# A change to a kernel

A Trainium2 kernel in raw Bass. Each change is traced through the code before it is run; then its result is given, and at the end why.

## The inputs

From the reference program:

~~~python
D_MODEL = 1024
BATCH = 1
SEQ = 512
DEPTH = 2
DEC_BATCH = 8
DEC_SEQ = 1
PAST_LEN = 2048
PAGE_SIZE = 128
N_META = 16
N_MIXERS = 2
N_ATTN_LAYERS = (DEPTH + 1) // 2
N_SSD_LAYERS = DEPTH // 2
N_HEADS = 16
HEAD_DIM = D_MODEL // N_HEADS
N_KV_HEADS = 4
N_IDX_HEADS = 8
IDX_DIM = 64
TOPK_MAX = 256
Q_BLOCK = 128
Q_DIM = N_HEADS * HEAD_DIM
KV_DIM = N_KV_HEADS * HEAD_DIM
QI_DIM = N_IDX_HEADS * IDX_DIM
ATTN_IN_DIM = Q_DIM + 2 * KV_DIM + QI_DIM + IDX_DIM + N_IDX_HEADS
D_INNER = 2 * D_MODEL
SSD_HEAD_DIM = 64
SSD_HEADS = D_INNER // SSD_HEAD_DIM
SSD_GROUPS = 4
HEADS_PER_GROUP = SSD_HEADS // SSD_GROUPS
D_STATE = 128
CONV_W = 4
CONV_DIM = D_INNER + 2 * SSD_GROUPS * D_STATE
SSD_IN_DIM = D_INNER + CONV_DIM + SSD_HEADS
CHUNK = 128
FFN_HIDDEN = 2816
EPS = 1e-6
kernel_name = 'dsa_ssd_macaron_meta_hybrid_step'
~~~

The reference program's inputs, by name, type and shape:

~~~text
x_prompt: float32 [1, 512, 1024]
x_sample: float32 [8, 1, 1024]
cache_k: float32 [1, 161, 128, 4, 64]
cache_v: float32 [1, 161, 128, 4, 64]
cache_kidx: float32 [1, 161, 128, 64]
page_table: int32 [8, 16]
state_ssm: float32 [1, 8, 32, 64, 128]
state_conv: float32 [1, 8, 3, 3072]
meta_tokens: float32 [16, 1024]
norm_ffn_a: float32 [2, 1024]
w_ffn_a_in: float32 [2, 1024, 5632]
w_ffn_a_out: float32 [2, 2816, 1024]
norm_mix: float32 [2, 1024]
norm_ffn_b: float32 [2, 1024]
w_ffn_b_in: float32 [2, 1024, 5632]
w_ffn_b_out: float32 [2, 2816, 1024]
w_attn_in: float32 [1, 1024, 2120]
q_norm: float32 [1, 64]
k_norm: float32 [1, 64]
kidx_norm: float32 [1, 64]
w_attn_out: float32 [1, 1024, 1024]
w_ssd_in: float32 [1, 1024, 5152]
conv_w: float32 [1, 4, 3072]
conv_b: float32 [1, 3072]
dt_bias: float32 [1, 32]
a_log: float32 [1, 32]
d_skip: float32 [1, 32]
gate_norm: float32 [1, 2048]
w_ssd_out: float32 [1, 2048, 1024]
~~~

## The kernel

This version passes the check below. Parts that the changes do not touch are left out, as marked.

~~~python
from contextlib import ExitStack
import numpy as np
import concourse.bass as bass
from concourse import mybir
F32 = mybir.dt.float32
F32R = mybir.dt.float32r
BF16 = mybir.dt.bfloat16
I32 = mybir.dt.int32
U32 = mybir.dt.uint32
ALU = mybir.AluOpType
ACT = mybir.ActivationFunctionType
AX = mybir.AxisListType
ds = bass.ds
P = 128
D = 1024
DT = D // P
META, SEQ, S = 16, 512, 8
T = META + SEQ
N = T + S
H = N // 2
# ... lines 21 to 23 left out
NH, NKV, REP, HD = 16, 4, 4, 64
# ... lines 25 to 34 left out
DI = 2048
ZT, XT, BT, CT = 16, 16, 4, 4
CVT = XT + BT + CT
SH, SG = 32, 4
# ... lines 39 to 42 left out
BLK = 16
CREDIT = 2
NORM_AT = 6
SECTIONS = []
# ... lines 47 to 49 left out
    for g, kt in enumerate(GROUPS):
# ... lines 51 to 60 left out
BASE = {name: base for name, base, _ in SECTIONS}
COUNT = {name: count for name, _, count in SECTIONS}
# ... lines 63 to 67 left out
        self.eng, self.sem, self.n, self.at = eng, sem, 0, 0
    def link(self, ins):
        ins.then_inc(self.sem, 1)
        self.n += 1
        self.eng.wait_ge(self.sem, self.n + self.at)
# ... lines 73 to 79 left out
        self.at = i * per
# ... lines 81 to 84 left out
        self.at = 0
def build(nc, I, O, upto=99):
    ctx = ExitStack()
    def sb(name, shape, dt=F32, where=None):
        return (where or ctx).enter_context(nc.sbuf_tensor(name, shape, dt))
    def sem(name):
        return ctx.enter_context(nc.semaphore(name))
    acc = ctx.enter_context(nc.psum_tensor("acc", [P, 8, 512], F32))
    xT = sb("xT", [P, DT, N])
    raw = sb("raw", [P, 2, BLK * P])
    wh, wl = sb("wh", [P, 2, BLK * P], F32R), sb("wl", [P, 2, BLK * P], F32R)
    scr = sb("scr", [P, 4, N])
    silu_a, hid = scr[:, 0:2], scr[:, 2:4]
    sq, ssum, rstd = sb("sq", [P, N]), sb("ssum", [P, N]), sb("rstd", [P, N])
# ... lines 99 to 105 left out
    w_loaded = [sem("w_loaded0"), sem("w_loaded1")]
    wh_ready, wl_ready = sem("wh_ready"), sem("wl_ready")
    chunk_done = sem("chunk_done")
    epilogue_done = sem("epilogue_done")
# ... lines 110 to 112 left out
    ssum_ready, norm_sum_done, std_ready = sem("ssum_ready"), sem("norm_sum_done"), sem("std_ready")
    x_squared, sq_ready = sem("x_squared"), sem("sq_ready")
    xh_ready, xl_ready = sem("xh_ready"), sem("xl_ready")
    gate_in_ready, hid_ready = sem("gate_in_ready"), sem("hid_ready")
    dve_chain, pool_chain, act_chain = sem("dve_chain"), sem("pool_chain"), sem("act_chain")
    out_done = sem("out_done")
    ident, negm = sb("ident", [P, P]), sb("negm", [P, P])
# ... lines 120 to 137 left out
    xh, xl = sb("xh", [P, DT, N], F32R, x_ctx), sb("xl", [P, DT, N], F32R, x_ctx)
# ... lines 139 to 181 left out
    ssd_ctx = ExitStack()
    zT = sb("zT", [P, ZT, N], F32, ssd_ctx)
    xbc = sb("xbc", [P, CVT, N], F32, ssd_ctx)
    convw, convb = sb("convw", [P, CVT, 4], F32, ssd_ctx), sb("convb", [P, CVT], F32, ssd_ctx)
    window = sb("window", [P, CVT, S, 4], F32, ssd_ctx)
    tail = sb("tail", [P, CVT, 3], F32, ssd_ctx)
    featp = sb("featp", [P, 2, XT], F32, ssd_ctx)
    headp = sb("headp", [P, 2, SH], F32, ssd_ctx)
# ... lines 190 to 195 stand in the diff
    y_ctx.close()
    x_ctx.close()
    scan_ctx = ExitStack()
    hst = sb("hst", [P, SH, HD], F32, scan_ctx)
    xr, xd = sb("xr", [P, SH, HD], F32, scan_ctx), sb("xd", [P, SH, HD], F32, scan_ctx)
# ... lines 201 to 210 stand in the diff
    def halves(ap):
        return ap.rearrange("p (h n) -> p h n", h=2)
    def pair(slot, t=0, lo=0):
        return acc[:, slot * 4 + 2 * t:slot * 4 + 2 * t + 2, 0:(N - lo) // 2]
    def kept_from(section):
        return META if section in ("in30", "in31", "out30", "out31", "ssd_out") else 0
    def half_of(lo, h):
        return slice(lo + h * ((N - lo) // 2), lo + (h + 1) * ((N - lo) // 2))
    def chunks(eng, count, body, chain=None, per=0):
        if count // 2:
            with eng.Fori(0, count // 2) as i:
                if chain:
                    chain.loop(i, 2 * per)
                for u in range(2):
                    body(i * 2, u)
                if chain:
                    chain.end(count // 2)
        if count % 2:
            if chain:
                chain.loop(0, per)
            body(0, count - 1)
            if chain:
                chain.end(1)
    def sp_stream(sp, section, source, width, start=0, beside=None, between=None):
        base, count = BASE[section], COUNT[section]
        def load(i, u, wait=True):
            slot = (base + u) % 2
            if wait:
                sp.wait_ge(wl_ready, i + (base + u - 1))
            src = source[ds(i + (start + u), 1)].rearrange("a p c -> p (a c)")
            sp.dma_start(raw[:, slot, 0:width], src).then_inc(w_loaded[slot], 16)
        if base == 0:
            with sp.Fori(1, count // 2) as i:
                for u in range(2):
                    load(i * 2, u)
                beside(i - 1)
        elif beside:
            with sp.Fori(0, count // 2) as i:
                for u in range(2):
                    load(i * 2, u)
                beside(i)
        elif between:
            load(0, 0)
            load(0, 1)
            between()
            with sp.Fori(1, count // 2) as i:
                for u in range(2):
                    load(i * 2, u)
            if count % 2:
                load(0, count - 1)
        else:
            chunks(sp, count, load)
    def act_round(act, base, i, u):
        n, slot = base + u, (base + u) % 2
        act.wait_ge(chunk_done, i + (n + 1))
        act.wait_ge(w_loaded[slot], 8 * i + 16 * (n // 2 + 1))
        nc.scalar.activation(wh[:, slot], raw[:, slot], ACT.Copy).then_inc(wh_ready, 1)
# ... lines 268 to 274 left out
        base, gb = BASE[f"in{f}{g}"], GBASE[f, g]
# ... lines 276 to 289 left out
        base, count = BASE[section], COUNT[section]
# ... lines 291 to 298 left out
        base, count = BASE[section], COUNT[section]
# ... lines 300 to 307 left out
        n, slot = base + u, (base + u) % 2
# ... lines 309 to 319 left out
        base, gb = BASE[f"in{f}{g}"], GBASE[f, g]
# ... lines 321 to 341 left out
        base, count = BASE[section], COUNT[section]
# ... lines 343 to 351 left out
    def dve_residual(dve, section, scale, tiles=1, ahead=True):
        base, count = BASE[section], COUNT[section]
# ... lines 354 to 374 left out
    def dve_normed_out(dve, chain, section, dst, k, count, first=0, tiles=2):
        base = BASE[section] + first
# ... lines 377 to 403 left out
    def pool_sumsq(pool, chain, k, section, tiles=1):
# ... lines 405 to 416 left out
    def pool_rests(pool, base, count):
        pool.wait_ge(wl_ready, base)
        def body(i, u):
            n, slot = base + u, (base + u) % 2
            pool.wait_ge(wh_ready, i + (n + 1))
            nc.gpsimd.tensor_tensor(wl[:, slot], raw[:, slot], wh[:, slot].bitcast(F32),
                                    ALU.subtract).then_inc(wl_ready, 1)
        chunks(pool, count, body)
    def pool_ffn_in(pool, chain, f, g):
        base, gb, count = BASE[f"in{f}{g}"], GBASE[f, g], COUNT[f"in{f}{g}"]
# ... lines 427 to 436 left out
        first = [BASE["in00"], BASE["attn_in"], BASE["in10"], BASE["in20"], BASE["ssd_in"], BASE["in30"]][k]
# ... lines 438 to 441 left out
        slot, first = norm_slot(k)
# ... lines 443 to 453 left out
    def pe_pairs(pe, section, ready, first=0, count=None, tiles=2, norm=None):
        base = BASE[section] + first
        lo = META if section == "ssd_in" and first == 13 else kept_from(section)
        def body(i, u, norm=None):
            n, slot = base + u, (base + u) % 2
            pe.wait_ge(epilogue_done, i + (n + 1))
            pe.wait_ge(wl_ready, i + (n + 1))
            for kt in range(DT):
                if norm is not None and kt == (NORM_AT if norm else NORM_AT + 1):
                    pe_norm(pe, norm)
                ready(kt)
                for t in range(tiles):
                    c = (kt * 2 + t) * P
                    for w, x in ((wh, xh), (wh, xl), (wl, xh)):
                        for h in range(2):
                            mm = nc.tensor.matmul(acc[:, slot * 4 + 2 * t + h, 0:(N - lo) // 2], w[:, slot, c:c + P],
                                                  x[:, kt, half_of(lo, h)],
                                                  start=(kt == 0 and w is wh and x is xh),
                                                  stop=(kt == DT - 1 and w is wl))
            mm.then_inc(chunk_done, 1)
        count = COUNT[section] if count is None else count
        if norm is None:
            chunks(pe, count, body)
            return
        body(0, 0, norm)
        pe.wait_ge(std_ready, norm + 1)
        body(0, 1)
        with pe.Fori(1, count // 2) as i:
            for u in range(2):
                body(i * 2, u)
    def pe_singles(pe, section, kts, rh, rl, ready):
        base, lo = BASE[section], kept_from(section)
# ... lines 486 to 531 left out
    dve_side = sem("dve_side")
# ... lines 533 to 541 left out
    SKEYS = NPG + 1
# ... lines 543 to 588 left out
        for c, first, m in VBLOCKS:
# ... lines 590 to 596 left out
        mm = nc.tensor.matmul(acc[:, 7, 64:96], swap[:], hT[:, QI0:QI0 + QIT, T:N], start=True, stop=True)
# ... lines 598 to 607 left out
        mm = nc.tensor.matmul(acc[:, 7, 128:192], ones[0:S, :], wsel[:].rearrange("p s h -> p (s h)"), start=True, stop=True)
# ... lines 609 to 1239 left out
    conv_ready, conv_used = sem("conv_ready"), sem("conv_used")
    params_loaded, dt_turned, dt_ready = sem("params_loaded"), sem("dt_turned"), sem("dt_ready")
    dt_e, dt_x = sem("dt_e"), sem("dt_x")
    cum_done, cum_read, decay_ready = sem("cum_done"), sem("cum_read"), sem("decay_ready")
    xturned, xr_ready, xd_ready = sem("xturned"), sem("xr_ready"), sem("xd_ready")
    cb_done, cb_ready = sem("cb_done"), sem("cb_ready")
    ab_done, ec_ready, cs_ready = sem("ab_done"), sem("ec_ready"), sem("cs_ready")
    arg_ready, e_ready, m_ready = sem("arg_ready"), sem("e_ready"), sem("m_ready")
    y_done, st_done, y_read, h_ready = sem("y_done"), sem("st_done"), sem("y_read"), sem("h_ready")
# ... lines 1249 to 1254 stand in the diff
    yn_ready, yh_ready, yl_ready = sem("yn_ready"), sem("yh_ready"), sem("yl_ready")
    SSD_STORES = 3
    CONVS = 2 * 12
    BX, BC = XT, XT + BT
    scrf = scr[:].rearrange("p a n -> p (a n)")
# ... lines 1260 to 1267 stand in the diff
        k = NORM["ssd"]
        def params():
            sp.wait_ge(epilogue_done, BASE["ssd_in"] + CREDIT)
            for dst, name in ((convw, "conv_w"), (convb, "conv_b"), (window, "state_conv"), (featp, "feature_params")):
                sp.dma_start(dst[:].rearrange({2: "p a -> p a", 3: "p a b -> p (a b)", 4: "p a b c -> p (a b c)"}[len(dst.shape)]),
# ... lines 1273 to 1305 stand in the diff
        def normed(kt):
# ... lines 1307 to 1330 stand in the diff
                    h = 4 * b + i
                    mm = nc.tensor.matmul(acc[:, 6 + b % 2, i * m:(i + 1) * m], dA[0:m, c, h:h + 1].broadcast_to([m, P]),
# ... lines 1333 to 1337 left out
            def y(b):
# ... lines 1339 to 1344 left out
                for i in range(4):
                    h = 4 * b + i
                    rows = slice((h % 2) * HD, (h % 2) * HD + HD)
# ... lines 1348 to 1361 left out
            for b in range(9):
                if b < 8:
                    if b % 2 == 0:
                        if b >= 4:
                            pe.wait_ge(cb_ready, SG * c + b // 2 - 1)
                        cb(b // 2)
                    ab(b)
                if b >= 1:
                    y(b - 1)
                    if b % 2 == 0:
# ... lines 1372 to 1397 stand in the diff
                mm = nc.tensor.matmul(acc[:, (g % 2) * 2 + h, 0:(N - META) // 2], ones[:], ssum[:, half_of(META, h)],
                                      start=True, stop=True)
            mm.then_inc(gsum_done, 1)
        pe.wait_ge(gstd, SG)
        pe_singles(pe, "ssd_out", XT, lambda kt: yh[:, kt], lambda kt: yl[:, kt], lambda kt: pe.wait_ge(yl_ready, kt + 1))
    def act_ssd(act):
        base = BASE["ssd_in"]
        def conv_tail(i, u):
# ... lines 1406 to 1408 left out
            nc.scalar.copy(tail[:, tiles, :], stage[:, :, T:T + 3]).then_inc(tail_kept, 1)
        def conv_silu(i, u):
            for t in range(2):
                tile = ds(i * 2 + (2 * u + t), 1)
                nc.scalar.activation(xbc[:, tile, 0:T].rearrange("p a n -> p (a n)"), conv[:, t], ACT.Silu,
                                     bias=convb[:, tile]).then_inc(conv_used, 1)
        def conv_chunk(i, u, first=False):
# ... lines 1416 to 1430 stand in the diff
            for u in range(2):
                conv_chunk(i * 2, u)
# ... lines 1433 to 1451 stand in the diff
            nc.scalar.activation(decay[0:m], decay[0:m], ACT.Exp).then_inc(decay_ready, 1)
            for b in range(8):
# ... lines 1454 to 1457 left out
                src = acc[:, 6 + b % 2, 0:4 * m].rearrange("p (i l) -> p i l", i=4)
                if c:
# ... lines 1460 to 1467 stand in the diff
                act.wait_ge(gated, n + 1)
                if n >= 1:
                    act.wait_ge(gsum_step, n)
                nc.scalar.activation(sq[:, META:N], xbc[:, n, META:N], ACT.Square).then_inc(gsq, 1)
            act.wait_ge(gsum_done, g + 1)
            if g:
                act.wait_ge(yn_ready, GAIN * g)
            nc.scalar.activation(halves(rstd[:, META:N]), acc[:, (g % 2) * 2:(g % 2) * 2 + 2, 0:(N - META) // 2], ACT.Sqrt, bias=epsc[:, 0:1],
                                 scale=SG / DI).then_inc(gstd, 1)
            for t in range(GAIN):
# ... lines 1478 to 1485 stand in the diff
        base = BASE["ssd_in"]
        k = NORM["ssd"]
        dve.wait_ge(g_ready, GBASE[2, 1] + GROUPS[1] + CREDIT)
        nc.vector.memset(stage[:, :, 0:3], 0.0).then_inc(conv_ready, CREDIT)
        nc.vector.memset(credit[:, 3:4], 0.0).then_inc(conv_used, CREDIT)
        nc.vector.memset(credit[:, 2:3], 0.0).then_inc(tail_kept, 1)
        dve.wait_ge(conv_ready, 2)
        def conv_chunk(i, u, first=False):
            n, slot = base + u, (base + u) % 2
# ... lines 1495 to 1501 stand in the diff
            for t in range(2):
                nc.vector.tensor_tensor(halves(stage[:, t, 3:3 + N]), pair(slot, t), halves(rstd[:]), ALU.mult
                                        ).then_inc(epilogue_done if t else dve_side, 1)
            dve.wait_ge(epilogue_done, i + (n + 1 + CREDIT))
# ... lines 1506 to 1517 left out
        with dve.Fori(1, 6) as i:
            chain.loop(i, 12)
            chain.at = (i - 1) * 12
# ... lines 1521 to 1569 stand in the diff
                dve.wait_ge(xd_ready, c)
            nc.vector.tensor_copy(cum[0:m, 0], acc[0:m, 5, 0:SH]).then_inc(dve_side, 1)
            chain.link(nc.vector.tensor_copy(cum[:, 1], acc[:, 5, SH:2 * SH]))
            nc.vector.tensor_tensor(decay[0:m], cum[0:m, 1], cum[0:m, 0], ALU.subtract).then_inc(cum_read, 1)
            dve.wait_ge(xturned, c + 1)
            nc.vector.tensor_tensor(xr[0:m], acc[0:m, 0:4, :].rearrange("p b (h d) -> p (b h) d", d=HD),
                                    dtok[0:m, c].unsqueeze(2).broadcast_to([m, SH, HD]), ALU.mult).then_inc(xr_ready, 1)
# ... lines 1577 to 1579 left out
            def arg(b):
# ... lines 1581 to 1584 left out
                for i in range(4):
                    h = 4 * b + i
                    ins = nc.vector.tensor_scalar(Et[0:m, b % 2, i, 0:m], acc[0:m, 6 + b % 2, i * m:(i + 1) * m],
# ... lines 1588 to 1602 left out
            def outputs(g):
# ... lines 1604 to 1615 left out
                else:
# ... lines 1617 to 1619 left out
                    nc.vector.tensor_tensor(hg, hg, st, ALU.add).then_inc(h_ready, 1)
            for b in range(10):
# ... lines 1622 to 1624 left out
                    arg(b)
                if 1 <= b <= 8:
# ... lines 1627 to 1660 stand in the diff
                y = xbc[:, t, META:N]
                nc.vector.tensor_tensor(y, y, zT[:, t, META:N], ALU.mult).then_inc(gated, 1)
        gate(0)
        for g in range(SG):
# ... lines 1665 to 1667 left out
            chain.link(nc.vector.reciprocal(rstd[:, META:N], rstd[:, META:N]))
            for t in range(g * GAIN, (g + 1) * GAIN):
                y = xbc[:, t, META:N]
# ... lines 1671 to 1679 stand in the diff
            if c:
                pool.wait_ge(st_done, SG * c)
            nc.gpsimd.tensor_tensor(xd[0:m], xr[0:m], decay[0:m].unsqueeze(2).broadcast_to([m, SH, HD]), ALU.mult
                                    ).then_inc(xd_ready, 1)
            if c:
                for b in range(8):
                    pool.wait_ge(ec_ready, 8 * (c - 1) + b + 1)
# ... lines 1687 to 1699 stand in the diff
                pool.wait_ge(gsq, n + 1)
                if t == 0:
                    if g:
                        pool.wait_ge(gsum_done, g)
                    else:
                        pool.wait_ge(norm_sum_done, NORM["ssd"] + 1)
                    ins = nc.gpsimd.tensor_copy(ssum[:, META:N], sq[:, META:N])
# ... lines 1707 to 1712 left out
            for t in range(GAIN):
                n = g * GAIN + t
                pool.wait_ge(yh_ready, n + 1)
                nc.gpsimd.tensor_tensor(yl[:, n, META:N], xbc[:, n, META:N], yh[:, n, META:N].bitcast(F32), ALU.subtract
                                        ).then_inc(yl_ready, 1)
    tail_kept = sem("tail_kept")
# ... lines 1719 to 1725 stand in the diff
    def last(f):
# ... lines 1727 to 1815 left out
        chain = Chain(dve, dve_chain)
# ... lines 1817 to 1849 left out
        chain = Chain(pool, pool_chain)
# ... lines 1851 to 1905 left out
    rest = heads[:, D:]
    cols = np.concatenate([q, rest, np.zeros((D, 18 * P - D - rest.shape[1]), np.float32)], axis=1)
# ... lines 1908 to 1924 left out
    z, xbc, dt = w[:, :DI], w[:, DI:DI + CVT * P], w[:, DI + CVT * P:]
# ... lines 1926 to 1945 left out
    hp = r["hT"].reshape(P, SH, HD).transpose(1, 2, 0).reshape(1, 1, SH, HD, P)
    hs = r["hs"].transpose(0, 2, 1, 3).reshape(1, S, SH, HD, P)
# ... lines 1948 to 1957 left out
    ins = {k[3:]: nc.dram_tensor(k, v.shape, mybir.dt.from_np(v.dtype), kind="ExternalInput").ap() for k, v in arrays.items()}
# ... lines 1959 to 1962 left out
~~~

## The check

Each version is built for the chip and then run in the instruction-level simulator with its race detector on. The run must end, and the outputs must be finite and agree with the reference within bounds. A version can fail by a data race, a semaphore race, a deadlock, NaN or inf, wrong values, a read of memory that it has not written, or a refusal by the build. The simulator fills memory that was never written with NaN and refuses most reads of bytes that still belong to an earlier tile.

## Change 1, to the kernel above

~~~diff
--- before.py
+++ after.py
@@ -190,6 +190,7 @@
     dtok, dA = sb("dtok", [P, 5, SH], F32, ssd_ctx), sb("dA", [P, 5, SH], F32, ssd_ctx)
     decay, cum = sb("decay", [P, SH], F32, ssd_ctx), sb("cum", [P, 2, SH], F32, ssd_ctx)
     cdecay = sb("cdecay", [P, SH], F32, ssd_ctx)
+    dt_zero, headT = sb("dt_zero", [P, 5 * SH], F32, ssd_ctx), sb("headT", [SH, 2], F32, ssd_ctx)
     ssd_ctx.close()
     y_ctx = ExitStack()
     yl = sb("yl", [P, XT, N], F32R, y_ctx)
@@ -201,10 +202,6 @@
     Et = sb("Et", [P, 2, 4, P], F32, scan_ctx)
     Ct = sb("Ct", [P, 2, 4, P], F32, scan_ctx)
     scan_ctx.close()
-    step_ctx = ExitStack()
-    hs = sb("hs", [P, 2, XT, P], F32, step_ctx)
-    hp = sb("hp", [P, 2, XT, P], F32, step_ctx)
-    step_ctx.close()
     yh_ctx = ExitStack()
     yh = sb("yh", [P, XT, N], F32R, yh_ctx)
     yh_ctx.close()
@@ -1249,6 +1246,9 @@
     ssd_out_done, sx_done, sx_ready = sem("ssd_out_done"), sem("sx_done"), sem("sx_ready")
     hs_loaded = [sem("hs_loaded0"), sem("hs_loaded1")]
     bc_done, bx_ready, hs_decayed, hs_ready = sem("bc_done"), sem("bx_ready"), sem("hs_decayed"), sem("hs_ready")
+    sd_x, sd_e = sem("sd_x"), sem("sd_e")
+    x_away, x_back = sem("x_away"), sem("x_back")
+    gz_done, gz_read = sem("gz_done"), sem("gz_read")
     hc_ready = sem("hc_ready")
     hs_stored = [sem("hs_stored0"), sem("hs_stored1")]
     gated, gsq, gsum_ready, gsum_done, gstd = sem("gated"), sem("gsq"), sem("gsum_ready"), sem("gsum_done"), sem("gstd")
@@ -1260,8 +1260,11 @@
     half_scr = scrf.rearrange("p (u n) -> p u n", u=2)
     stage, conv = half_scr[:, :, 0:3 + N], half_scr[:, :, 3 + N:3 + N + T]
     Btok, CBm = scrf[:, 0:512], scrf[:, 512:768].rearrange("p (a l) -> p a l", a=2)
-    dtx, dax = (scrf[:, 768 + 128 * a:896 + 128 * a].rearrange("p (t s) -> p t s", s=S) for a in range(2))
-    ysam = scrf[:, 1024:1152].rearrange("p (t s) -> p t s", s=S)
+    dtx, dax, ysam = (ssum[:, 128 * a:128 * (a + 1)].rearrange("p (t s) -> p t s", s=S) for a in range(3))
+    hs = xT[:].rearrange("p t n -> p (t n)")[:, 0:2 * XT * P].rearrange("p (u t n) -> p u t n", u=2, t=XT)
+    x_kept = O["yT"].rearrange("(t p) n -> p t n", p=P)
+    hp = scrf[:, 0:XT * P].rearrange("p (u t n) -> p u t n", u=2, t=XT // 2)
+    sdt = cum[0:SH].rearrange("p a h -> p (a h)")
     SCHUNKS = [(c, min(P, T - c * P)) for c in range(5)]
     GAIN, GEXP = XT // SG, SH // SG
     def sp_ssd(sp):
@@ -1273,33 +1276,53 @@
                              I[name]).then_inc(params_loaded, 16)
             sp.dma_start(headp[:].rearrange("p a b -> p (a b)"), I["head_params"].partition_broadcast(P).rearrange(
                 "p a b -> p (a b)")).then_inc(params_loaded, 16)
-        sp_stream(sp, "ssd_in", I["w_ssd_in"], BLK * P, between=params)
-        base = BASE["ssd_out"]
-        for u in range(2):
-            sp.wait_ge(wl_ready, base + u - 1)
-            sp.dma_start(raw[:, (base + u) % 2], I["w_ssd_out"][u]).then_inc(w_loaded[(base + u) % 2], 16)
-        sp.wait_ge(conv_used, CREDIT + CONVS + 1)
-        sp.dma_start(O["conv_prompt"], tail[:].rearrange("p a b -> p (a b)")).then_inc(ssd_out_done, 16)
-        sp.dma_start(O["conv_sample"], window[:].rearrange("p a b c -> p (a b c)")).then_inc(ssd_out_done, 16)
+            for a in range(2):
+                sp.dma_start(headT[:, a:a + 1], I["head_params"].rearrange("o (a h) -> a h o", a=2)[a]).then_inc(params_loaded, 16)
+        def weights(n):
+            at, source = BASE["ssd_in"] + n, I["w_ssd_in"][n] if n < 21 else I["w_ssd_out"][n - 21]
+            sp.wait_ge(wl_ready, at - 1)
+            sp.dma_start(raw[:, at % 2], source).then_inc(w_loaded[at % 2], 16)
+        def load_state(s):
+            if s >= 2:
+                sp.wait_ge(hc_ready, 2 * (s - 1))
+                sp.wait_ge(hs_stored[s % 2], 16 * (s // 2))
+            sp.dma_start(hs[:, s % 2], I["state_ssm"][s]).then_inc(hs_loaded[s % 2], 16)
+        weights(0)
+        weights(1)
+        params()
+        sp.dma_start(x_kept, xT[:]).then_inc(x_away, 16)
+        with sp.Fori(1, 6) as i:
+            for u in range(2):
+                at = BASE["ssd_in"] + u
+                sp.wait_ge(wl_ready, i * 2 + (at - 1))
+                sp.dma_start(raw[:, at % 2], I["w_ssd_in"][ds(i * 2 + u, 1)].rearrange("a p c -> p (a c)")
+                             ).then_inc(w_loaded[at % 2], 16)
+        weights(12)
+        sp.wait_ge(x_away, 16)
+        sp.wait_ge(norm_sum_done, k + 1)
+        sp.wait_ge(xl_ready, DT * (k + 1))
+        load_state(0)
+        load_state(1)
+        for b in range(12):
+            if b < 10:
+                weights(13 + b)
+            if 2 <= b - 3 < S:
+                load_state(b - 3)
+            if 0 <= b - 4 < S:
+                store_state(sp, b - 4)
+            if b == 4:
+                sp.wait_ge(conv_used, CREDIT + CONVS + 1)
+                sp.dma_start(O["conv_prompt"], tail[:].rearrange("p a b -> p (a b)")).then_inc(ssd_out_done, 16)
+                sp.dma_start(O["conv_sample"], window[:].rearrange("p a b c -> p (a b c)")).then_inc(ssd_out_done, 16)
+        for e in range(2):
+            sp.wait_ge(hs_stored[e], 16 * S // 2)
+        sp.dma_start(xT[:], x_kept).then_inc(x_back, 16)
         sp.wait_ge(h_ready, SG * 5)
         sp.dma_start(O["hT"], hst[:].rearrange("p h d -> p (h d)")).then_inc(ssd_out_done, 16)
-        sp.wait_ge(y_read, SG * 5)
-        sp.wait_ge(ssd_out_done, 48)
-        for s in range(S):
-            if s >= 2:
-                sp.wait_ge(hc_ready, s - 1)
-                sp.wait_ge(hs_stored[s % 2], 16 * (s // 2))
-            sp.dma_start(hs[:, s % 2], I["state_ssm"][s]).then_inc(hs_loaded[s % 2], 16)
-            if s >= 1:
-                store_state(sp, s - 1)
-        store_state(sp, S - 1)
-        for e in range(2):
-            sp.wait_ge(hs_stored[e], 16 * S // 2)
-        for u in range(2, COUNT["ssd_out"]):
-            sp.wait_ge(wl_ready, base + u - 1)
-            sp.dma_start(raw[:, (base + u) % 2], I["w_ssd_out"][u]).then_inc(w_loaded[(base + u) % 2], 16)
+        for n in range(23, 21 + COUNT["ssd_out"]):
+            weights(n)
     def store_state(sp, s):
-        sp.wait_ge(hs_ready, s + 1)
+        sp.wait_ge(hs_ready, 2 * (s + 1))
         sp.dma_start(O["hs"][s], hs[:, s % 2]).then_inc(hs_stored[s % 2], 16)
     def pe_ssd(pe):
         k = NORM["ssd"]
@@ -1307,24 +1330,75 @@
             pe.wait_ge(xl_ready, DT * k + kt + 1)
         pe_pairs(pe, "ssd_in", normed, 0, 12, norm=k)
         pe_pairs(pe, "ssd_in", normed, 12, 1, 1)
-        pe_pairs(pe, "ssd_in", normed, 13, 8)
+        def gate_tile(b, t):
+            n = BASE["ssd_in"] + 13 + b
+            slot = n % 2
+            if t == 0:
+                pe.wait_ge(wl_ready, n + 1)
+                pe.wait_ge(gz_read, b) if b else pe.wait_ge(epilogue_done, n - 1 + CREDIT)
+            elif b:
+                pe.wait_ge(epilogue_done, n + CREDIT)
+            for kt in range(DT):
+                c = (kt * 2 + t) * P
+                for w, x in ((wh, xh), (wh, xl), (wl, xh)):
+                    for h in range(2):
+                        mm = nc.tensor.matmul(acc[:, 2 * t + h, 0:(N - META) // 2], w[:, slot, c:c + P],
+                                              x[:, kt, half_of(META, h)], start=(kt == 0 and w is wh and x is xh),
+                                              stop=(kt == DT - 1 and w is wl))
+            mm.then_inc(chunk_done if t else gz_done, 1)
+        def turn_dt():
+            pe.wait_ge(epilogue_done, BASE["ssd_in"] + 13 + CREDIT)
+            for c, m in SCHUNKS:
+                m = m + S if c == 4 else m
+                mm = nc.tensor.transpose(acc[0:m, 5, c * SH:(c + 1) * SH], sq[0:SH, c * P:c * P + m], ident[0:SH, 0:SH])
+            mm.then_inc(dt_turned, 1)
+        def spread_dt():
+            pe.wait_ge(sx_ready, 1)
+            for h in range(SH):
+                rows = slice((h % 2) * HD, (h % 2) * HD + HD)
+                mm = nc.tensor.matmul(acc[rows, 4, h // 2 * 2 * S:(h // 2 + 1) * 2 * S], ident[0:SH, h:h + 1].broadcast_to([SH, HD]),
+                                      sdt[:, 0:2 * S], start=True, stop=True)
+            mm.then_inc(sx_done, 1)
+        def spread_bc(s):
+            if s == 0:
+                pe.wait_ge(conv_used, CREDIT + CONVS + 1)
+            if s == 1:
+                pe.wait_ge(sx_ready, 2)
+                pe.wait_ge(dt_x, 1)
+            if s >= 2:
+                pe.wait_ge(hc_ready, 2 * (s - 1))
+            for a, first in enumerate((BX, BC)):
+                for g in range(SG):
+                    mm = nc.tensor.matmul(acc[:, 6 - 2 * (s % 2) + a, g * P:(g + 1) * P],
+                                          xbc[:, first + g, T + s:T + s + 1].broadcast_to([P, P]), ident[:],
+                                          start=True, stop=True)
+            mm.then_inc(bc_done, 1)
+        for b in range(8):
+            gate_tile(b, 0)
+            if b == 0:
+                turn_dt()
+            gate_tile(b, 1)
+            if b == 0:
+                spread_dt()
+            spread_bc(b)
+        pe.wait_ge(dt_ready, 1)
+        pe.wait_ge(gz_read, 8)
         pe.wait_ge(epilogue_done, BASE["ssd_out"] + CREDIT)
         for c, m in SCHUNKS:
-            m = m + S if c == 4 else m
-            mm = nc.tensor.transpose(acc[0:m, 7, c * SH:(c + 1) * SH], sq[0:SH, c * P:c * P + m], ident[0:SH, 0:SH])
-        mm.then_inc(dt_turned, 1)
-        pe.wait_ge(dt_ready, 1)
-        pe.wait_ge(conv_used, CREDIT + CONVS + 1)
-        for c, m in SCHUNKS:
             cols = slice(c * P, c * P + m)
+            def turn_x(first, last):
+                for t in range(first, last):
+                    mm = nc.tensor.transpose(acc[0:m, t // 4, (t % 4) * P:(t % 4 + 1) * P], xbc[:, t, cols], ident[:])
+                return mm
             if c:
                 pe.wait_ge(y_read, SG * c)
                 pe.wait_ge(h_ready, SG * c)
+            else:
+                turn_x(0, XT)
+                pe.wait_ge(hc_ready, 2 * S)
             nc.tensor.matmul(acc[0:m, 5, 0:SH], upto1[0:m, 0:m], dA[0:m, c, :], start=True, stop=True)
             nc.tensor.matmul(acc[:, 5, SH:2 * SH], ones[0:m, :], dA[0:m, c, :], start=True, stop=True).then_inc(cum_done, 1)
-            for t in range(XT + BT):
-                mm = nc.tensor.transpose(acc[0:m, t // 4, (t % 4) * P:(t % 4 + 1) * P], xbc[:, t, cols], ident[:])
-            mm.then_inc(xturned, 1)
+            turn_x(0 if c else XT, XT + BT).then_inc(xturned, 1)
             def ab(b):
                 pe.wait_ge(arg_ready, 8 * c + b - 1) if 8 * c + b >= 2 else None
                 for i in range(4):
@@ -1372,26 +1446,8 @@
                         state(b // 2 - 1)
         pe.wait_ge(y_read, SG * 5)
         pe.wait_ge(h_ready, SG * 5)
-        pe.wait_ge(sx_ready, 1)
-        for h in range(SH):
-            rows = slice((h % 2) * HD, (h % 2) * HD + HD)
-            for a, src in enumerate((dtok[0:24, 4, h:h + 1], decay[0:24, h:h + 1])):
-                mm = nc.tensor.matmul(acc[rows, a, h // 2 * S:(h // 2 + 1) * S], src.broadcast_to([24, HD]),
-                                      ident[0:24, 16:24], start=True, stop=True)
-        mm.then_inc(sx_done, 1)
-        for s in range(S):
-            if s >= 2:
-                pe.wait_ge(hc_ready, s - 1)
-            for a, first in enumerate((BX, BC)):
-                for g in range(SG):
-                    mm = nc.tensor.matmul(acc[:, 2 + 2 * a + s % 2, g * P:(g + 1) * P],
-                                          xbc[:, first + g, T + s:T + s + 1].broadcast_to([P, P]), ident[:],
-                                          start=True, stop=True)
-            mm.then_inc(bc_done, 1)
         for g in range(SG):
             pe.wait_ge(gsum_ready, g + 1)
-            if g == 0:
-                pe.wait_ge(hc_ready, S)
             if g >= 2:
                 pe.wait_ge(gstd, g - 1)
             for h in range(2):
@@ -1416,15 +1472,19 @@
             act_round(act, base + 1, i, u)
             if first:
                 act_std(act, NORM["ssd"])
-                act.wait_ge(params_loaded, 16 * 5)
+                act.wait_ge(params_loaded, 16 * 7)
             else:
                 conv_tail(i, u - 1)
                 conv_silu(i, u - 1)
-        def gate_chunk(i, u):
-            act_round(act, base + 14, i, u)
-            act.wait_ge(epilogue_done, i + (base + 13 + u + 1 + CREDIT))
-            z = zT[:, ds(i * 2 + 2 * u, 2), META:N]
+        def gate_silu(b):
+            act.wait_ge(epilogue_done, base + 13 + b + 1 + CREDIT)
+            z = zT[:, 2 * b:2 * b + 2, META:N]
             nc.scalar.activation(z, z, ACT.Silu).then_inc(act_chain, 1)
+        def decayed_state(s):
+            act.wait_ge(hs_loaded[s % 2], 16 * (s // 2 + 1))
+            for t in range(XT):
+                ins = nc.scalar.activation(hs[:, s % 2, t], hs[:, s % 2, t], ACT.Copy, scale=dax[:, t, s:s + 1])
+                ins.then_inc(hs_decayed if t % 8 == 7 else act_chain, 1)
         conv_chunk(0, 0, True)
         conv_chunk(0, 1)
         with act.Fori(1, 6) as i:
@@ -1433,19 +1493,30 @@
         act_round(act, base + 13, 0, 0)
         conv_tail(0, 11)
         conv_silu(0, 11)
-        gate_chunk(0, 0)
+        act_round(act, base + 14, 0, 0)
+        act.wait_ge(sd_x, 1)
+        nc.scalar.activation(sdt[:, 24:32], sdt[:, 16:24], ACT.Exp, scale=-1.0).then_inc(sd_e, 1)
+        nc.scalar.activation(headT[:, 1:2], headT[:, 1:2], ACT.Exp).then_inc(sd_e, 1)
         act.wait_ge(conv_ready, CREDIT + CONVS + 1)
         nc.scalar.activation(xbc[:, :, T:N], sconv, ACT.Silu).then_inc(conv_used, 1)
-        gate_chunk(0, 1)
-        with act.Fori(1, 4) as i:
-            for u in range(2):
-                gate_chunk(i * 2, u)
-        e, u1 = dtmp[:, 1], dtmp[:, 2]
-        act.wait_ge(dt_x, 1)
-        nc.scalar.activation(e, dtmp[:, 0], ACT.Exp, scale=-1.0).then_inc(dt_e, 1)
-        act.wait_ge(dt_x, 2)
-        nc.scalar.activation(dtmp[:, 3], u1, ACT.Ln).then_inc(dt_e, 1)
-        nc.scalar.activation(headp[:, 1], headp[:, 1], ACT.Exp).then_inc(dt_e, 1)
+        act.wait_ge(sd_x, 2)
+        nc.scalar.activation(sdt[:, 40:48], sdt[:, 32:40], ACT.Ln).then_inc(sd_e, 1)
+        act.wait_ge(sd_x, 3)
+        nc.scalar.activation(sdt[:, 8:16], sdt[:, 8:16], ACT.Exp).then_inc(sx_ready, 1)
+        gate_silu(0)
+        for b in range(1, 8):
+            act_round(act, base + 14 + b, 0, 0)
+            if b == 1:
+                act.wait_ge(dt_x, 1)
+                nc.scalar.activation(dt_exp, dt_d, ACT.Exp, scale=-1.0).then_inc(dt_e, 1)
+                nc.scalar.activation(headp[:, 1], headp[:, 1], ACT.Exp).then_inc(dt_e, 1)
+                act.wait_ge(sx_ready, 2)
+            if b == 2:
+                act.wait_ge(dt_x, 2)
+                nc.scalar.activation(dt_ln, dt_1e, ACT.Ln).then_inc(dt_e, 1)
+            decayed_state(b - 1)
+            gate_silu(b)
+        decayed_state(S - 1)
         for c, m in SCHUNKS:
             act.wait_ge(cum_read, c + 1)
             nc.scalar.activation(cdecay[:], cum[:, 1], ACT.Exp).then_inc(decay_ready, 1)
@@ -1460,8 +1531,6 @@
                     nc.scalar.activation(Ct[:, b % 2, :, 0:m], src, ACT.Exp).then_inc(ec_ready, 1)
                 act.wait_ge(arg_ready, k + 1)
                 nc.scalar.activation(Et[0:m, b % 2, :, 0:m], Et[0:m, b % 2, :, 0:m], ACT.Exp).then_inc(e_ready, 1)
-        act.wait_ge(h_ready, SG * 5)
-        nc.scalar.activation(decay[0:24], dA[0:24, 4], ACT.Exp).then_inc(sx_ready, 1)
         for g in range(SG):
             for t in range(GAIN):
                 n = g * GAIN + t
@@ -1478,8 +1547,7 @@
                 n = g * GAIN + t
                 act.wait_ge(yn_ready, n + 1)
                 if n == 0:
-                    for e in range(2):
-                        act.wait_ge(hs_stored[e], 16 * S // 2)
+                    act.wait_ge(ssd_out_done, 48)
                 nc.scalar.activation(yh[:, n, META:N], xbc[:, n, META:N], ACT.Copy).then_inc(yh_ready, 1)
         act_rounds(act, "ssd_out")
     def dve_ssd(dve, chain):
@@ -1495,7 +1563,7 @@
             dve_rest(dve, base + 1, i, u)
             if first:
                 dve_rstd(dve, chain, k)
-                dve.wait_ge(params_loaded, 16 * 5)
+                dve.wait_ge(params_loaded, 16 * 7)
             dve.wait_ge(conv_ready, i * 2 + (2 * u + 2))
             dve.wait_ge(chunk_done, i + (n + 1 + CREDIT))
             dve.wait_ge(tail_kept, i + (u + 1))
@@ -1521,49 +1589,105 @@
             for u in range(2):
                 conv_chunk(i * 2, u)
             chain.end(5)
+        n = base + 12
+        dve.wait_ge(chunk_done, n + 1 + CREDIT)
+        nc.vector.tensor_tensor(halves(sq[0:SH]), acc[0:SH, (n % 2) * 4:(n % 2) * 4 + 2, 0:H], halves(rstd[0:SH]), ALU.mult
+                                ).then_inc(epilogue_done, 1)
+        s8 = [sdt[:, 8 * a:8 * (a + 1)] for a in range(8)]
+        s_dt, s_dA, s_abs, s_exp, s_1e, s_ln, s_x, s_zero = s8
+        dve.wait_ge(epilogue_done, n + 1 + CREDIT)
+        chain.link(nc.vector.tensor_scalar(s_x, sq[0:SH, T:N], headT[:, 0:1], None, ALU.add))
+        nc.vector.scalar_tensor_tensor(s_abs, s_x, -1.0, s_x, ALU.mult, ALU.max).then_inc(sd_x, 1)
         dve.wait_ge(conv_used, CREDIT + CONVS)
         dve.wait_ge(tail_kept, 13)
         dve.wait_ge(conv_ready, CREDIT + CONVS)
         chain.link(nc.vector.tensor_tensor(swork, window[:], convw[:].unsqueeze(2).broadcast_to([P, CVT, S, 4]), ALU.mult))
         chain.link(nc.vector.tensor_reduce(sconv, swork, AX.X, ALU.add))
         nc.vector.tensor_tensor(sconv, sconv, convb[:].unsqueeze(2).broadcast_to([P, CVT, S]), ALU.add).then_inc(conv_ready, 1)
-        n = base + 12
-        dve.wait_ge(chunk_done, n + 1 + CREDIT)
-        nc.vector.tensor_tensor(halves(sq[0:SH]), acc[0:SH, (n % 2) * 4:(n % 2) * 4 + 2, 0:H], halves(rstd[0:SH]), ALU.mult
-                                ).then_inc(epilogue_done, 1)
-        def gate_chunk(i, u):
-            n, slot = base + 13 + u, (base + 13 + u) % 2
-            dve.wait_ge(chunk_done, i + (n + 1 + CREDIT))
-            for t in range(2):
-                z = halves(zT[:, ds(i * 2 + (2 * u + t), 1), META:N].rearrange("p a n -> p (a n)"))
-                nc.vector.tensor_tensor(z, pair(slot, t, META), halves(rstd[:, META:N]), ALU.mult
-                                        ).then_inc(epilogue_done if t else dve_side, 1)
-        chunks(dve, 8, gate_chunk)
-        x, e, u1, ln = dtmp[:, 4], dtmp[:, 1], dtmp[:, 2], dtmp[:, 3]
+        dve.wait_ge(sd_e, 1)
+        nc.vector.tensor_scalar(s_1e, s_exp, 1.0, None, ALU.add).then_inc(sd_x, 1)
+        dve.wait_ge(sd_x, 2)
+        chain.link(nc.vector.tensor_scalar(s_abs, s_1e, 1.0, None, ALU.subtract))
+        chain.link(nc.vector.tensor_scalar(s_zero, s_abs, 0.0, None, ALU.is_equal))
+        chain.link(nc.vector.tensor_tensor(s_abs, s_abs, s_zero, ALU.add))
+        chain.link(nc.vector.reciprocal(s_abs, s_abs))
+        dve.wait_ge(sd_e, 3)
+        chain.link(nc.vector.tensor_tensor(s_ln, s_ln, s_abs, ALU.mult))
+        chain.link(nc.vector.tensor_tensor(s_ln, s_ln, s_zero, ALU.add))
+        chain.link(nc.vector.tensor_tensor(s_ln, s_ln, s_exp, ALU.mult))
+        chain.link(nc.vector.scalar_tensor_tensor(s_dt, s_x, 0.0, s_ln, ALU.max, ALU.add))
+        chain.link(nc.vector.tensor_scalar(s_x, s_dt, -1.0, None, ALU.mult))
+        nc.vector.tensor_scalar(s_dA, s_x, headT[:, 1:2], None, ALU.mult).then_inc(sd_x, 1)
+        def gate_out(b, t):
+            n = base + 13 + b
+            dve.wait_ge(chunk_done, n + 1 + CREDIT) if t else dve.wait_ge(gz_done, b + 1)
+            z = halves(zT[:, 2 * b + t, META:N])
+            nc.vector.tensor_tensor(z, acc[:, 2 * t:2 * t + 2, 0:(N - META) // 2], halves(rstd[:, META:N]), ALU.mult
+                                    ).then_inc(epilogue_done if t else gz_read, 1)
+        def over_state(s, hf, a, src, ready):
+            for g in (2 * hf, 2 * hf + 1):
+                h4 = hp[:, hf, g % 2 * GAIN:(g % 2 + 1) * GAIN]
+                ins = nc.vector.tensor_tensor(h4, acc[:, 6 - 2 * (s % 2) + a, g * P:(g + 1) * P].unsqueeze(1).broadcast_to([P, GAIN, P]),
+                                              src[:, g * GAIN:(g + 1) * GAIN], ALU.mult)
+                ins.then_inc(ready if g % 2 else dve_side, 1)
+        def outer(s):
+            dve.wait_ge(bc_done, s + 1)
+            if s:
+                dve.wait_ge(hs_reduced, 2 * s)
+            for hf in range(2):
+                over_state(s, hf, 0, dtx[:, :, s:s + 1].broadcast_to([P, XT, P]), bx_ready)
+        def read_out(s):
+            for hf in range(2):
+                j = 2 * s + hf
+                dve.wait_ge(hs_ready, j + 1)
+                over_state(s, hf, 1, hs[:, s % 2], hc_ready)
+                dve.wait_ge(hc_ready, j + 1)
+                nc.vector.tensor_reduce(ysam[:, hf * 8:hf * 8 + 8, s], hp[:, hf], AX.X, ALU.add).then_inc(hs_reduced, 1)
+        gate_out(0, 0)
+        dve.wait_ge(dt_turned, 1)
+        dve.wait_ge(sd_x, 3)
+        chain.link(nc.vector.memset(dt_x0, 0.0))
+        nc.vector.tensor_copy(dt_x0[:, 0:4 * SH], acc[:, 5, 0:4 * SH]).then_inc(dve_side, 1)
+        chain.link(nc.vector.tensor_copy(dt_x0[0:24, 4 * SH:5 * SH], acc[0:24, 5, 4 * SH:5 * SH]))
+        x3 = dt_x0.rearrange("p (c h) -> p c h", h=SH)
+        chain.link(nc.vector.tensor_tensor(x3, x3, headp[:, 0].unsqueeze(1).broadcast_to([P, 5, SH]), ALU.add))
+        nc.vector.scalar_tensor_tensor(dt_d, dt_x0, -1.0, dt_x0, ALU.mult, ALU.max).then_inc(dt_x, 1)
+        gate_out(0, 1)
+        dve.wait_ge(sx_done, 1)
         dve.wait_ge(conv_used, CREDIT + CONVS + 1)
-        chain.link(nc.vector.memset(x, 0.0))
-        dve.wait_ge(dt_turned, 1)
-        nc.vector.tensor_copy(x[:, 0:4 * SH], acc[:, 7, 0:4 * SH]).then_inc(dve_side, 1)
-        chain.link(nc.vector.tensor_copy(x[0:24, 4 * SH:5 * SH], acc[0:24, 7, 4 * SH:5 * SH]))
-        x3 = x.rearrange("p (c h) -> p c h", h=SH)
-        chain.link(nc.vector.tensor_tensor(x3, x3, headp[:, 0].unsqueeze(1).broadcast_to([P, 5, SH]), ALU.add))
-        nc.vector.scalar_tensor_tensor(dtmp[:, 0], x, -1.0, x, ALU.mult, ALU.max).then_inc(dt_x, 1)
-        dve.wait_ge(dt_e, 1)
-        nc.vector.tensor_scalar(u1, e, 1.0, None, ALU.add).then_inc(dt_x, 1)
-        dve.wait_ge(dt_x, 2)
-        d, zero = dtmp[:, 0], dtmp[:, 5]
-        chain.link(nc.vector.tensor_scalar(d, u1, 1.0, None, ALU.subtract))
-        chain.link(nc.vector.tensor_scalar(zero, d, 0.0, None, ALU.is_equal))
-        chain.link(nc.vector.tensor_tensor(d, d, zero, ALU.add))
-        chain.link(nc.vector.reciprocal(d, d))
-        dve.wait_ge(dt_e, 3)
-        chain.link(nc.vector.tensor_tensor(ln, ln, d, ALU.mult))
-        chain.link(nc.vector.tensor_tensor(ln, ln, zero, ALU.add))
-        chain.link(nc.vector.tensor_tensor(ln, ln, e, ALU.mult))
-        dtf = dtok[:].rearrange("p c h -> p (c h)")
-        chain.link(nc.vector.scalar_tensor_tensor(dtf, x, 0.0, ln, ALU.max, ALU.add))
-        nc.vector.scalar_tensor_tensor(dA[:], dtok[:], -1.0, headp[:, 1].unsqueeze(1).broadcast_to([P, 5, SH]),
-                                       ALU.mult, ALU.mult).then_inc(dt_ready, 1)
+        both = acc[:, 4, 0:XT * 2 * S].rearrange("p (t s) -> p t s", s=2 * S)
+        chain.link(nc.vector.tensor_copy(dax, both[:, :, S:2 * S]))
+        nc.vector.tensor_tensor(dtx, both[:, :, 0:S], xbc[:, 0:XT, T:N], ALU.mult).then_inc(sx_ready, 1)
+        dve.wait_ge(sx_ready, 2)
+        for b in range(1, 8):
+            outer(b - 1)
+            if b == 1:
+                dve.wait_ge(dt_e, 1)
+                nc.vector.tensor_scalar(dt_1e, dt_exp, 1.0, None, ALU.add).then_inc(dt_x, 1)
+            if b == 2:
+                dve.wait_ge(dt_x, 2)
+                chain.link(nc.vector.tensor_scalar(dt_d, dt_1e, 1.0, None, ALU.subtract))
+                chain.link(nc.vector.tensor_scalar(dt_zero[:], dt_d, 0.0, None, ALU.is_equal))
+                chain.link(nc.vector.tensor_tensor(dt_d, dt_d, dt_zero[:], ALU.add))
+                chain.link(nc.vector.reciprocal(dt_d, dt_d))
+            if b == 3:
+                dve.wait_ge(dt_e, 3)
+                chain.link(nc.vector.tensor_tensor(dt_ln, dt_ln, dt_d, ALU.mult))
+                chain.link(nc.vector.tensor_tensor(dt_ln, dt_ln, dt_zero[:], ALU.add))
+                chain.link(nc.vector.tensor_tensor(dt_ln, dt_ln, dt_exp, ALU.mult))
+                chain.link(nc.vector.scalar_tensor_tensor(dt_ln, dt_x0, 0.0, dt_ln, ALU.max, ALU.add))
+                nc.vector.scalar_tensor_tensor(dA[:], dtok[:], -1.0, headp[:, 1].unsqueeze(1).broadcast_to([P, 5, SH]),
+                                               ALU.mult, ALU.mult).then_inc(dt_ready, 1)
+            gate_out(b, 0)
+            read_out(b - 1)
+            gate_out(b, 1)
+        outer(S - 1)
+        read_out(S - 1)
+        xs = xbc[:, 0:XT, T:N]
+        dve.wait_ge(hs_reduced, 2 * S)
+        chain.link(nc.vector.tensor_tensor(xs, xs, featp[:, 0].unsqueeze(2).broadcast_to([P, XT, S]), ALU.mult))
+        chain.link(nc.vector.tensor_tensor(xs, xs, ysam, ALU.add))
+        dve.wait_ge(dt_ready, 1)
         for c, m in SCHUNKS:
             dve.wait_ge(cum_done, c + 1)
             if c:
@@ -1627,34 +1751,6 @@
                     times_cb(b - 1)
                 if b >= 3 and b % 2 == 1:
                     outputs((b - 3) // 2)
-        dve.wait_ge(sx_done, 1)
-        chain.link(nc.vector.tensor_copy(dax, acc[:, 1, 0:XT * S].rearrange("p (t s) -> p t s", s=S)))
-        nc.vector.tensor_tensor(dtx, acc[:, 0, 0:XT * S].rearrange("p (t s) -> p t s", s=S), xbc[:, 0:XT, T:N], ALU.mult
-                                ).then_inc(sx_ready, 1)
-        dve.wait_ge(sx_ready, 2)
-        for s in range(S):
-            e = s % 2
-            dve.wait_ge(bc_done, s + 1)
-            if s == 0:
-                dve.wait_ge(ssd_out_done, 48)
-            if s >= 2:
-                dve.wait_ge(hs_reduced, s - 1)
-            hp4 = hp[:, e].rearrange("p (g t) n -> p g t n", g=SG)
-            for g in range(SG):
-                ins = nc.vector.tensor_tensor(hp4[:, g], acc[:, 2 + e, g * P:(g + 1) * P].unsqueeze(1).broadcast_to([P, GAIN, P]),
-                                              dtx[:, g * GAIN:(g + 1) * GAIN, s].unsqueeze(2).broadcast_to([P, GAIN, P]), ALU.mult)
-                ins.then_inc(bx_ready if g == SG - 1 else dve_side, 1)
-            dve.wait_ge(hs_ready, s + 1)
-            for g in range(SG):
-                ins = nc.vector.tensor_tensor(hp4[:, g], acc[:, 4 + e, g * P:(g + 1) * P].unsqueeze(1).broadcast_to([P, GAIN, P]),
-                                              hs[:, e, g * GAIN:(g + 1) * GAIN, :], ALU.mult)
-                ins.then_inc(hc_ready if g == SG - 1 else dve_side, 1)
-            dve.wait_ge(hc_ready, s + 1)
-            nc.vector.tensor_reduce(ysam[:, :, s], hp[:, e], AX.X, ALU.add).then_inc(hs_reduced, 1)
-        xs = xbc[:, 0:XT, T:N]
-        dve.wait_ge(hs_reduced, S)
-        chain.link(nc.vector.tensor_tensor(xs, xs, featp[:, 0].unsqueeze(2).broadcast_to([P, XT, S]), ALU.mult))
-        chain.link(nc.vector.tensor_tensor(xs, xs, ysam, ALU.add))
         dve.wait_ge(y_read, SG * 5)
         def gate(g):
             for t in range(g * GAIN, (g + 1) * GAIN):
@@ -1671,9 +1767,28 @@
                 nc.vector.scalar_tensor_tensor(y, y, featp[:, 1, t:t + 1], rstd[:, META:N], ALU.mult, ALU.mult
                                                ).then_inc(yn_ready, 1)
         dve.wait_ge(wl_ready, BASE["ssd_out"] + 1)
+        dve.wait_ge(x_back, 16)
         dve_residual(dve, "ssd_out", 1.0)
     def pool_ssd(pool, chain):
-        pool_rests(pool, BASE["ssd_in"] + 13, COUNT["ssd_in"] - 12)
+        def rest(n):
+            slot = n % 2
+            pool.wait_ge(wh_ready, n + 1)
+            nc.gpsimd.tensor_tensor(wl[:, slot], raw[:, slot], wh[:, slot].bitcast(F32), ALU.subtract).then_inc(wl_ready, 1)
+        def stepped_state(s):
+            for hf in range(2):
+                j = 2 * s + hf
+                pool.wait_ge(hs_decayed, j + 1)
+                pool.wait_ge(bx_ready, j + 1)
+                h8 = hs[:, s % 2, 8 * hf:8 * hf + 8]
+                nc.gpsimd.tensor_tensor(h8, h8, hp[:, hf], ALU.add).then_inc(hs_ready, 1)
+        base = BASE["ssd_in"]
+        pool.wait_ge(wl_ready, base + 13)
+        rest(base + 13)
+        rest(base + 14)
+        for b in range(1, 8):
+            rest(base + 14 + b)
+            stepped_state(b - 1)
+        stepped_state(S - 1)
         for c, m in SCHUNKS:
             pool.wait_ge(decay_ready, 2 * c + 2)
             pool.wait_ge(xr_ready, 2 * c + 1)
@@ -1687,13 +1802,6 @@
                     c4 = Ct[:, b % 2, :, 0:m]
                     nc.gpsimd.tensor_tensor(c4, c4, xbc[:, BC + b // 2, c * P:c * P + m].unsqueeze(1).broadcast_to([P, 4, m]),
                                             ALU.mult).then_inc(cs_ready, 1)
-        pool.wait_ge(sx_ready, 2)
-        for s in range(S):
-            e = s % 2
-            pool.wait_ge(hs_loaded[e], 16 * (s // 2 + 1))
-            chain.link(nc.gpsimd.tensor_tensor(hs[:, e], hs[:, e], dax[:, :, s].unsqueeze(2).broadcast_to([P, XT, P]), ALU.mult))
-            pool.wait_ge(bx_ready, s + 1)
-            nc.gpsimd.tensor_tensor(hs[:, e], hs[:, e], hp[:, e], ALU.add).then_inc(hs_ready, 1)
         for g in range(SG):
             for t in range(GAIN):
                 n = g * GAIN + t
@@ -1719,7 +1827,9 @@
     gsum_step, hs_reduced = sem("gsum_step"), sem("hs_reduced")
     swork = scrf[:, 0:CVT * S * 4].rearrange("p (t s j) -> p t s j", t=CVT, s=S)
     sconv = scrf[:, CVT * S * 4:CVT * S * 5].rearrange("p (t s) -> p t s", t=CVT)
-    dtmp = scrf[:, 1152:1152 + 6 * 5 * SH].rearrange("p (a n) -> p a n", a=6)
+    sq3 = sq[:, 0:3 * 5 * SH].rearrange("p (a n) -> p a n", a=3)
+    dt_x0, dt_exp, dt_1e = sq3[:, 0], sq3[:, 1], sq3[:, 2]
+    dt_ln, dt_d = dtok[:].rearrange("p c h -> p (c h)"), dA[:].rearrange("p c h -> p (c h)")
     AFTER = {0: NORM["attn"], 1: NORM["ffn2"], 2: NORM["ssd"]}
     ffns = ["ffn0", "attn", "ffn1", "ffn2", "ssd", "ffn3"]
     order = ffns[:upto]
~~~

### Trace

1. Hunks in order.
 - Allocation: adds `dt_zero`, `headT` to `ssd_ctx`; drops `step_ctx`.
 - Semaphores: adds `sd_x`, `sd_e`, `x_away`, `x_back`, `gz_done`, `gz_read`.
 - Aliases: `dtx, dax, ysam` on `ssum`; `hs` on `xT`; `hp` on `scrf`; `sdt` on `cum`; `x_kept` on `O["yT"]`.
 - SP: two `headT` loads, copy of `xT` out and back, state loads and stores woven between weight loads.
 - PE: `gate_tile` on banks 0-3, `turn_dt` on 5, `spread_dt` on 4, `spread_bc` on 4-7; old step block removed.
 - ACT: small softplus chain, `decayed_state`, new `yh` wait.
 - DVE: sample dt chain, `outer`, `read_out`, `gate_out`; old step block removed; `x_back` wait.
 - Pool: `rest`, `stepped_state`; old step block removed.
 - `dtmp` becomes pieces of `sq`, `dtok`, `dA`, and the new `dt_zero`.

2. Is the PSUM slot of the dt chunk clear of gate banks? Per FFN: 22 input chunks and an even number of output chunks. Attention input is 18 tiles, so 9 chunks; its output count is even. `BASE["ssd_in"]` comes out odd (127 if attention output is 4 chunks). Call it 127. The dt chunk is 139, slot 1, banks 4 and 5. `gate_tile(0,0)` waits `epilogue_done >= 139 + 2`, which covers chunk 138 on banks 0-3. `turn_dt` waits 142, covering chunk 139, before writing bank 5. Banks agree.

3. Gate trips. b=1, t=0: `gz_read >= 1` frees banks 0 and 1; t=1 waits `epilogue_done >= 143`, covering chunk 140. b=7, t=1 waits 149, covering 146. `gate_out(b,1)` waits `chunk_done`, 2 credits included. `turn_x(0, XT)` follows `gz_read >= 8` and `epilogue_done >= 150`, so banks 0-3 are drained.

4. Banks 4-7. `spread_bc(0)` uses 6 and 7; chunk 137 is drained. `spread_bc(1)` uses 4 and 5 after `sx_ready >= 2` (DVE has read bank 4) and `dt_x >= 1` (bank 5 read). `spread_bc(s)`, s from 2, waits `hc_ready >= 2*(s-1)`, the reads of state s-2 on the same banks. The scan's `hc_ready >= 2*S` precedes writes to 4-7. Each bank reuse is fenced.

5. Sample dt chain. `sdt` is 64 columns on 32 partitions, eight groups of 8. ACT reads 16:24 (`s_abs`) and writes 24:32 (`s_exp`); Ln takes 32:40 to 40:48; the last Exp works in 8:16 (`s_dA`). `sd_x` goes 1, 2, 3 from DVE; `sd_e` 1, 2, 3 from ACT. `headT[:,1:2]` is exponentiated before `sd_e` reaches 3, which DVE waits for. `params_loaded` is now seven loads, and both waits say `16 * 7`. Every group read by `spread_dt` has a writer. The DRAM shape of `head_params` is not printed.

6. `sq` as `dt_x0`: the memset follows `dt_turned`, so PE has read columns 0:536, and `s_x` has already read `sq[0:SH, T:N]`. `dt_d` and `dt_ln` are `dA` and `dtok`, written before ACT or DVE reads them through `dt_x` and `dt_e`. `dt_zero` is written at b=2 and read at b=2 and 3. Reads follow writes.

7. `hp` on `scrf[:, 0:2048]` of 2144. It covers `swork` and `sconv`; `outer(0)` comes after `conv_used >= CREDIT + CONVS + 1`, when ACT has read `sconv`. For a half j, `outer` writes after `hs_reduced >= 2*s`; Pool adds after `bx_ready`; `read_out` overwrites after `hs_ready >= j+1`. The half is never held by two users.

8. Deadlock between weights and states? SP at b issues `weights(13+b)`, which waits `wl_ready >= 127+12+b`, so `rest(138+b)`. At b=5 that is `rest(143)`, Pool trip 2, preceded only by `stepped_state(0)`, whose state was loaded before the loop. `load_state(2)` at b=5 wants `hc_ready >= 2` and `hs_stored[0] >= 16`; `store_state(0)` was issued at b=4. At b=10 `load_state(7)` wants `hc_ready >= 12` and three stores of slot 1; `store_state(5)` was issued at b=9. The cycle does not form.

9. Taking over `xT`. The copy out follows `epilogue_done >= BASE["ssd_in"] + CREDIT`. `load_state(0)` waits `x_away`, `norm_sum_done >= k+1` and `xl_ready >= DT*(k+1)`, so the saved copy and the printed norm uses are finished. `xT` holds 8*536 = 4288 columns; `hs` takes 0:4096, slot 1 being 2048:4096.

10. Giving `xT` back. SP does `sp.wait_ge(hs_stored[e], 16 * S // 2)` for both slots, then `sp.dma_start(xT[:], x_kept)`. The stores read the same bytes and are complete at 64 each. Who else reads `hs`? DVE does, in `read_out`: `over_state(s, hf, 1, hs[:, s % 2], hc_ready)`. Is the last such read ordered before the write?

11. For s=6: the store of state 7 waits `hs_ready >= 16`; Pool's increment 16 waits `bx_ready >= 16`, the end of `outer(7)`; `outer(7)` waits `hs_reduced >= 14`, after `read_out(6)`. State 6 is closed by that chain.

12. For s=7: `read_out(7)` waits `hs_ready >= 15` for half 0 and `>= 16` for half 1, then reads columns 2048:4096. Its signals are `hc_ready` 15 and 16. SP's last wait on `hc_ready` is 12, in `load_state(7)`. `store_state(7)` waits only `hs_ready >= 16`, the same event that releases DVE's second half. Store completion therefore says nothing about DVE's `read_out(7)`. The later `h_ready` wait and the `weights(n)` waits stand after the restore on SP.

13. Could a weight wait carry it? The last one before the restore, `weights(22)`, needs `wl_ready >= 148`, satisfied by Pool's `rest(147)` before `stepped_state(6)`. It carries nothing about state 7. So the restore's write and DVE's final state reads run in parallel from one event, on the same SBUF bytes. The Trainium skill's overview says engines are independent and meet only through semaphores; no semaphore links this pair. A store DMA normally outlasts these reads, which makes the values likely right in practice, but leaves the order unproven.

14. Removed waits. The old `hs_stored` wait before `yh` gives way to `ssd_out_done >= 48`, which covers the `hT` store from `hst` under `yh`; `hs` is no longer there. DVE's old 48 wait stood before its first write to the old `hp`, also moved. `dve.wait_ge(x_back, 16)` precedes the residual. These replacements fit.

15. Forecast: shape and space questions on hidden lines do not decide. The missing link from `hc_ready` 16 (or `hs_reduced` 16) to the restore of `xT` exists on every schedule, so an ordering check should report a data race between SP's DMA write and DVE's `read_out(7)`. The remaining doubt is whether the detector reports the pair when the store's length separates them in time.

Verdict before the run: it fails with a data race (chance of passing: 13 in 100).

### Result

The version failed with a data race.

~~~text
RaceCondition: Single-core race (core 0)
WRITE(xT) without proper synchronization with prior op READ(xT) which is DVE instruction #1368, but this WRITE is only synchronized with DVE instructions through #1367. The current op is SDMA packets on HWDGE queue of SP (qSPDynamicHW) engines 0,1,2,3,4,5,6,7,8,9,10,11,12,13,14,15 (#384 on engine 0).
Prior Instruction I-6259 : DVE TensorTensor wait:S[hs_ready]>=15 out=[dt.float32@scr_set:[[2144, 128], [1, 512]]] in=[dt.float32@acc_set+2560:[[4096, 128], [0, 4], [1, 128]], dt.float32@xT_set+2048:[[4288, 128], [1, 512]]] op=AluOpType.mult  update:S[dve_side]++1
Current Instruction I-1758 :  SP DMACopy wait:S[hs_stored1]>=64 out=[dt.float32@xT_set:[[4288, 128], [536, 8], [1, 536]]] in=[dt.float32@out_yT_set:[[536, 128], [68608, 8], [1, 536]]] queue=qSPDynamicHW mode=Copy oob_is_err=True cce_op=AluOpType.bypass single_packet=False ant_dge_precooked=True  update:S[x_back]+=16
~~~

## Trying a fix

Steps 12 and 13 found this fault. READ #1368, I-6259, is `over_state` in `read_out(7)`: `hs_ready` >= 15, `xT` columns from 2048. WRITE I-1758 is SP's restore, held by `hs_stored1` >= 64. SP needs DVE's last state read, `hc_ready` 16.

~~~diff
--- before.py
+++ after.py
@@ -1317,4 +1317,5 @@
         for e in range(2):
             sp.wait_ge(hs_stored[e], 16 * S // 2)
+        sp.wait_ge(hc_ready, 2 * S)
         sp.dma_start(xT[:], x_kept).then_inc(x_back, 16)
         sp.wait_ge(h_ready, SG * 5)
~~~

`hc_ready` reaches 16 at the last multiply that reads `hs`, and the earlier DVE reads precede it; `tensor_reduce` reads only `hp`. The new wait cannot close a cycle: `read_out(7)` needs the weights up to `weights(21)` and all eight states, all issued by SP before it. `load_state` already uses this semaphore the same way. The remaining doubt is a second race among the many moved tiles, or one in left-out lines, that the first report hid. Chance of passing: 77 in 100.

The patched version passed the check.

The run confirms that the one added wait clears the reported race; the patched version was not run on a chip. The patch cures the fault: SP now waits for `hc_ready` 16, the last DVE multiply that reads `hs`, and not for the `tensor_reduce` after it, which reads only `hp`. It gives up only the overlap of the `xT` reload with those last multiplies. No printed line shows another place to mend.

## Why change 1 failed

The rule that decides is that a DMA may overwrite borrowed bytes only after a wait or an explicit drain that covers the last read of every engine. The completion of a store proves that the store has read them, and what was ordered before the store, but nothing about a read that runs beside it. The message shows this: the reload is synchronised with DVE only through #1367, and the first multiply of `read_out(7)` is #1368. The Trainium skill's overview calls unsynced access to the same memory a real hazard.

In the kernel before change 1, `hs` was a separate tensor in `step_ctx`, not laid over `xT`, and no load restored `xT`.

A chip is exposed, though whether timing ever corrupts values is not run.

The trace in hindsight. Step 12 decided it, and step 11 correctly closed state 6 through `hs_reduced >= 14`.

Step 13 is false in "run in parallel from one event": the first half of `read_out(7)` is released by `hs_ready` 15 and only the second by 16, and the reported instruction waits for 15.

Step 2's base of 127 rests on left-out lines. Step 13's "A store DMA normally outlasts these reads" is a guess.

The result settles step 15's doubt: the detector does report the pair. The patched version shows that the rest of change 1 passes the check once this wait is added.

To carry over. When a buffer is lent to another tensor and later reloaded by DMA, list every engine that reads the borrowed bytes, and check that the reload is ordered after each one's last read, by its own wait or through a chain of waits; a completed store of the same bytes covers only the store and what was ordered before it.
